# A change to a kernel

A Trainium2 kernel in raw Bass. Each change is traced through the code before it is run; then its result is given, and at the end why.

## The inputs

From the reference program:

~~~python
D_MODEL = 2048
BATCH = 1
SEQ = 256
DEPTH = 2
DEC_BATCH = 8
DEC_SEQ = 4
PAST_LEN = 2048
PAGE_SIZE = 128
N_MIXERS = 2
HEAD_SIZE = 64
N_HEADS = D_MODEL // HEAD_SIZE
DECAY_LORA = max(32, int(round(D_MODEL ** 0.5 * 1.8 / 32)) * 32)
AAA_LORA = max(32, int(round(D_MODEL ** 0.5 * 1.8 / 32)) * 32)
MV_LORA = max(32, int(round(D_MODEL ** 0.5 * 1.3 / 32)) * 32)
GATE_LORA = max(32, int(round(D_MODEL ** 0.8 * 0.6 / 32)) * 32)
GN_EPS = 64e-5
LN_EPS = 1e-5
POOL_WINDOWS = (2, 4, 8, 16)
POOL_GROUPS = len(POOL_WINDOWS)
POOL_GROUP_WIDTH = D_MODEL // POOL_GROUPS
POOL_BUF = max(POOL_WINDOWS) - 1
D_FF = int(math.ceil(8 * D_MODEL / 3 / 256)) * 256
ALPHA = (2 * DEPTH) ** 0.25
BETA = (8 * DEPTH) ** -0.25
N_RWKV = (DEPTH + N_MIXERS - 1) // N_MIXERS
N_POOL = DEPTH // N_MIXERS
kernel_name = "rwkv7_pool_interleaved_deepnorm_step"
_drawn_inputs = setup_inputs
def setup_inputs(seed: int = 0) -> dict:
    key = jax.random.key(seed)
    ks = iter(jax.random.split(key, 40))
    nrm = lambda shape, s: jax.random.normal(next(ks), shape, jnp.float32) * s
    D, H, N = D_MODEL, N_HEADS, HEAD_SIZE
    G, W = POOL_GROUPS, POOL_GROUP_WIDTH
    nv = max(N_RWKV - 1, 1)
    return {
        "x_prompt": nrm((BATCH, SEQ, D), 1.0),
        "x_sample": nrm((DEC_BATCH, DEC_SEQ, D), 1.0),
        "state_wkv": nrm((N_RWKV, DEC_BATCH, H, N, N), 0.3),
        "state_shift": nrm((N_RWKV, DEC_BATCH, D), 1.0),
        "state_pool": nrm((N_POOL, DEC_BATCH, POOL_BUF, D), 1.0),
        "ln_g": 1.0 + nrm((DEPTH, 2, D), 0.05),
        "ln_b": nrm((DEPTH, 2, D), 0.02),
        "rw_mu": jax.random.uniform(next(ks), (N_RWKV, 6, D), jnp.float32),
        "rw_wr": nrm((N_RWKV, D, D), D ** -0.5),
        "rw_wk": nrm((N_RWKV, D, D), D ** -0.5),
        "rw_wv": nrm((N_RWKV, D, D), D ** -0.5),
        "rw_wo": nrm((N_RWKV, D, D), D ** -0.5 * BETA),
        "rw_w0": jax.random.uniform(next(ks), (N_RWKV, D), jnp.float32, -3.0, 1.0),
        "rw_w1": nrm((N_RWKV, D, DECAY_LORA), D ** -0.5),
        "rw_w2": nrm((N_RWKV, DECAY_LORA, D), 0.1 * DECAY_LORA ** -0.5),
        "rw_a0": nrm((N_RWKV, D), 0.1),
        "rw_a1": nrm((N_RWKV, D, AAA_LORA), D ** -0.5),
        "rw_a2": nrm((N_RWKV, AAA_LORA, D), 0.3 * AAA_LORA ** -0.5),
        "rw_v0": nrm((nv, D), 0.1),
        "rw_v1": nrm((nv, D, MV_LORA), D ** -0.5),
        "rw_v2": nrm((nv, MV_LORA, D), 0.3 * MV_LORA ** -0.5),
        "rw_g1": nrm((N_RWKV, D, GATE_LORA), D ** -0.5),
        "rw_g2": nrm((N_RWKV, GATE_LORA, D), GATE_LORA ** -0.5),
        "rw_kk": 0.85 + nrm((N_RWKV, D), 0.05),
        "rw_ka": 1.0 + nrm((N_RWKV, D), 0.05),
        "rw_rk": nrm((N_RWKV, H, N), 0.1),
        "rw_gn_g": 1.0 + nrm((N_RWKV, D), 0.05),
        "rw_gn_b": nrm((N_RWKV, D), 0.02),
        "pool_w": nrm((N_POOL, G, W, W), W ** -0.5 * BETA),
        "pool_scale": 1.0 + nrm((N_POOL, D), 0.1),
        "ffn_w_in": nrm((DEPTH, D, 2 * D_FF), D ** -0.5),
        "ffn_w_down": nrm((DEPTH, D_FF, D), D_FF ** -0.5 * BETA),
    }
def setup_inputs(seed=0):
    import zlib
    import numpy as np
    out = dict(_drawn_inputs(seed))
    spreads = {}
    factors = {'rw_w1': 5.821, 'rw_w2': 5.273, 'rw_kk': 12.206, 'rw_gn_g': 5.953, 'rw_gn_b': 21.806}
    for name, (base, spread) in spreads.items():
        noise = np.random.default_rng([zlib.crc32(name.encode()), seed]).standard_normal(out[name].shape)
        drawn = base * np.exp(spread * noise) if base else spread * noise
        out[name] = jnp.asarray(drawn.astype(out[name].dtype))
    for name, factor in factors.items():
        out[name] = (out[name] * factor).astype(out[name].dtype)
    return out
~~~

## The kernel

This version passes the check below. Parts that the changes do not touch are left out, as marked.

~~~python
from contextlib import ExitStack
import numpy as np
import concourse.bass as bass
from concourse import mybir
F32 = mybir.dt.float32
F32R = mybir.dt.float32r
ACT = mybir.ActivationFunctionType
ALU = mybir.AluOpType
D = 2048
SEQ = 256
NSEQ, NSTEP = 8, 4
NS = NSEQ * NSTEP
T = SEQ + NS
HN = 64
H = D // HN
FF = 5632
P = 128
KC = D // P
# ... lines 19 to 28 left out
CH = 64
SLAB = dict(first=4, ffn0=24, pool=176, ffn1=180)
OUT = dict(first=0, o=20, ffn0=36, pool=156, ffn1=172)
FFN_SLABS, FFN_OUTS = 76, 60
# ... lines 33 to 41 left out
GATE, EARLY = 2, 3
UNITS = [("gate", u, 0) for u in range(6)] + [("early", m, a) for m in range(KC) for a in range(EARLY)]
UNITS += [("gate", u, 0) for u in (6, 7)] + [("late", m, 0) for m in range(KC)]
AHEAD, SLOTS = 3, 6
MU_ROW = dict(r=0, w=1, k=2, v=3, a=4, g=5)
PCOL = dict(w0=96, a0=112, k_k=128, k_a=144, r_k=160, gn_g=176, gn_b=192, scale=208, ln_g=256, ln_b=320)
def shape_constants():
# ... lines 49 to 62 left out
    half = lambda m: np.tile(m, (2, 1))
# ... lines 64 to 69 left out
    inv = np.ones((4, 16), np.float32)
    for g in range(4):
        w = 2 << g
        inv[g] = w / np.minimum(w, np.arange(16) + 1).astype(np.float32)
# ... lines 74 to 79 left out
    inv = np.concatenate([np.tile(inv.reshape(1, 64), (P, 1)), sel.reshape(P, 128)], 1)
    return perm, wkv, inv.astype(np.float32)
NW = P + 8 * CH + 64 + 8 + T + 1
class Chain:
    def __init__(self, eng, sem, per=0):
        self.eng, self.sem, self.per, self.i, self.n = eng, sem, per, 0, 0
    def turn(self, i):
# ... lines 87 to 92 left out
def build(nc, x_prompt, x_sample, state_wkv, state_shift, state_pool, ln_g, ln_b, rw_mu, rw_wr, rw_wk, rw_wv,
# ... lines 94 to 97 left out
    with ctx:
# ... lines 99 to 116 left out
        OMU = at("OMU", [P, 96], F32, after("PAR"))
        CP = at("CP", [P, 4 * P], F32, after("OMU"))
# ... lines 119 to 121 left out
        MH = [None, None]
        ML = [None, None]
        MH[0] = at("MH0", [P, KC, T], F32R, after("LHL"))
        ML[0] = at("ML0", [P, KC, T], F32R, after("MH0"))
        MH[1] = at("MH1", [P, KC, T], F32R, after("ML0"))
        ML[1] = at("ML1", [P, KC, T], F32R, after("MH1"))
        R = at("R", [P, KC, T], F32, after("ML1"))
        XX = at("XX", [P, KC, T], F32, after("R"))
        assert base + after("XX") <= nc.sbuf_usable_end, (base, after("XX"), nc.sbuf_usable_end)
        PR, PH, PL = [], [], []
# ... lines 132 to 156 left out
        TILES = dict(
            UT=[P, 2 * NS], K=[P, T], V=[P, T], SG=[P, T], A=[P, T], KK=[P, T], RKP=[P, T], BON=[P, T],
            S0N=[P, 4, P], S0T=[P, NSEQ, HN],
            AR=[P, 2, T], BK=[P, 2 * T],
            CS=[P, T], CSX=[P, T], PC=[P, T],
            TOK=[P, 2, 4, P], TS=[P, 3, HN],
# ... lines 163 to 169 stand in the diff
            pass
        pairs = []
        for b in range(2):
# ... lines 173 to 205 left out
        PS = [ctx.enter_context(nc.psum_tensor(f"PS{i}", [P, 512], F32)) for i in range(8)]
# ... lines 207 to 227 left out
        D0, D1 = PS[6], PS[7]
        def one(t, c):
            return t[:, bass.ds(c, 1), :].rearrange("p a t -> p (a t)")
        def chunk(z, i):
            return 2 * i + z.b
        def par(name, c):
            return PAR[:, bass.ds(PCOL[name] + c, 1)]
# ... lines 235 to 262 left out
        pc_used = sem("pc_used")
# ... lines 264 to 276 left out
        hid_self = sem("hid_self")
        stores = sem("stores")
# ... lines 279 to 293 stand in the diff
                self.sem, self.steps, self.n, self.at = sem(f"{name}_pair{b}"), steps, len(steps), 0
            def done(self, ins, step):
                assert self.steps[self.at % self.n] == step, (step, self.steps[self.at % self.n])
                self.at += 1
                ins.then_inc(self.sem, 1)
# ... lines 299 to 301 left out
        for b, z in enumerate(pairs):
            z.pe, z.dve, z.act = Steps("pe", PE_STEPS, b), Steps("dve", DVE_STEPS, b), Steps("act", ACT_STEPS, b)
            z.npe, z.ndve, z.nact = (Steps("norm_" + n, steps, b) for n, steps in NORM_STEPS.items())
            z.dpe, z.ddve, z.dact = (Steps("dense_" + n, DENSE_STEPS[n], b) for n in ("pe", "dve", "act"))
            z.s0in, z.stored, z.store_done = sem(f"s0in{b}"), sem(f"stored{b}"), sem(f"store_done{b}")
        xkept = sem("xkept")
        xback = sem("xback")
# ... lines 309 to 326 stand in the diff
            for letter in order:
                if letter == "U":
# ... lines 329 to 364 left out
        ln = {n: sem("ln_" + n) for n in ("x", "mean", "cen", "sq", "var", "sd", "rstd", "scaled", "done", "lo", "sum", "pairs")}
        HALVED = {0: 0, 2: KC}
        st = {n: sem("st_" + n) for n in ("x", "c", "cm", "fix", "shift", "sq", "tree", "all", "mean", "off", "cen", "d2", "var",
# ... lines 368 to 381 left out
        def _(sp):
# ... lines 383 to 406 left out
            def fetch(p):
                for j in range(PIECES):
                    slot = j % 3
                    sp.wait_ge(pc_lo, p * PIECES + (j + 1))
                    cs = bass.ds(p * P, P)
# ... lines 412 to 429 left out
            for e, (kind, m, a) in enumerate(UNITS):
# ... lines 431 to 433 left out
                else:
                    k0 = a if kind == "early" else EARLY
# ... lines 436 to 463 left out
            for q in range(4):
                cs = slice(q * 512, (q + 1) * 512)
# ... lines 466 to 572 left out
        def _(pe):
            def three(out, wh, wl, xh, xl, first, last):
                pe.matmul(out, wh, xh, start=first, stop=False)
                pe.matmul(out, wh, xl, start=False, stop=False)
                return pe.matmul(out, wl, xh, start=False, stop=last)
# ... lines 578 to 623 left out
            hr = [slice(0, HN), slice(HN, P)]
            def flat(t):
                return t.rearrange("p a b -> p (a b)")
            def await_step(steps, step, i, turn=0):
                value = steps.value(step, i, turn)
                if not isinstance(i, int):
                    value = pe.to_reg(value)
                    pe.wait_ge(const_in, 16)
                pe.wait_ge(steps.sem, value)
            def pair(z, p, i, part, done):
                PA, PB, PC = z.B
                blocks = [(t, h, r) for t in range(2) for h in range(2) for r in range(2)]
                def norm(step):
                    if done is None:
                        return
# ... lines 639 to 644 stand in the diff
                        z.npe.done(pe.matmul(PC[:, 0:T], HEADAVG, z.YT, start=True, stop=True), "var")
                if part == DENSE:
                    def ready(steps, step, turn=0):
                        await_step(steps, step, i, turn)
                    def arrived(j):
                        pe.wait_ge(pc_lo, p * PIECES + (j + 4))
                    other = pairs[1 - z.b]
                    ago = z.b - 1
                    def columns(bank, j, k0, xh, xl):
                        arrived(j)
                        slot = j % 3
                        for k in range(4):
# ... lines 657 to 681 stand in the diff
                        yield
                    yield
                    return
                if part == NORM:
# ... lines 686 to 699 left out
                def per_head(bank, col, lhs, rhs):
                    for q in hr:
                        x = rhs(q)
                        n = x.shape[1] * (x.shape[2] if len(x.shape) > 2 else 1)
                        ins = pe.matmul(bank[q, col:col + n], lhs(q), x, start=True, stop=True)
                    return ins
                if part == FRONT:
# ... lines 707 to 712 stand in the diff
                    yield
                    norm("var")
                    yield
                    await_step(z.ndve, "cen", i, -1)
                    await_step(z.nact, "var", i, -1)
                    await_step(z.act, "s0t", i)
                    await_step(z.dact, "v", i)
                    await_step(z.dve, "feats", i)
                    feats = [z.AR[:, 0, :], z.BF[:, :], z.BK[:, z.KF_AT:2 * T], z.V]
# ... lines 722 to 731 left out
                    await_step(z.act, "tok", i)
# ... lines 733 to 742 left out
                for lv in LEVELS[part]:
                    await_step(z.dve, f"turn{lv - 1}" if lv else "turn", i)
# ... lines 745 to 750 left out
                    if lv == 2:
                        await_step(z.act, "qt", i)
                        for b in range(NSEQ):
                            for h in range(2):
                                ins = pe.matmul(PA[hr[h], 320 + b * 8:320 + (b + 1) * 8], z.S0T[hr[h], b, :], z.WR[hr[h], b, :],
# ... lines 756 to 761 stand in the diff
                    if lv == 4:
                        await_step(z.dve, "snw2", i)
                        for b in range(4):
                            ins = pe.transpose(PA[:, b * P:(b + 1) * P], z.UVX[:, 2 * b:2 * b + 2, :], IDN)
                    z.pe.done(ins, f"x{lv}")
                    yield
                    if lv == 0:
                        await_step(z.dve, "masks", i)
                    await_step(z.dve, f"x{lv}", i)
                    ins = blockwise(PB, 0, lambda q, u: z.XL[q, u, :], lambda q, u: z.TT[q, 1, u, :])
                    if lv == 0:
                        ins = per_head(PB, 256, lambda q: z.XL[q, 4, :], lambda q: z.TT[q, 1, 4, :])
                    if lv == 1:
# ... lines 775 to 781 stand in the diff
                    yield
                if part == FRONT:
                    return
                await_step(z.act, "mv", i)
# ... lines 786 to 795 left out
                col = lambda t, r: slice(t * P + r * CH, t * P + (r + 1) * CH)
                def state(c):
                    t, rr = c // 2, hr[c % 2]
# ... lines 799 to 805 left out
                for t in range(2):
                    for h in range(2):
                        pe.matmul(PA[hr[h], t * P:(t + 1) * P], z.TOK[:, t, 3, hr[h]], z.KR[:, t, h, :], start=t == 0,
                                  stop=False)
                yield
                for c in range(1, 4):
# ... lines 812 to 834 stand in the diff
            weave("D" * PHASES[DENSE], pair, (0, 0, DENSE))
            pe.wait_ge(wkv_const, 16)
            def units():
                bank = [D0, D1]
                n = 0
                def take_output(n):
                    if n < 2:
                        pe.wait_ge(pairs[1].dact.sem, pairs[1].dact.value("v", KC // 2 - 1))
                    else:
                        pe.wait_ge(*evicted(n - 2))
                for e, (kind, m, a) in enumerate(UNITS):
                    pe.wait_ge(pc_lo, 3 + ALL + e + 1)
                    slot = e % SLOTS
                    if kind == "gate":
                        for c in range(2):
                            take_output(n)
                            for k in range(2):
                                cs = slice((2 * k + c) * P, (2 * k + c + 1) * P)
# ... lines 853 to 857 left out
                        ins.then_inc(pc_used, 1)
# ... lines 859 to 861 left out
                    k0 = 4 * (EARLY if kind == "late" else a)
                    if first:
                        take_output(n)
                    pe.wait_ge(ygl_ready, k0 + 4)
# ... lines 866 to 868 left out
                    ins.then_inc(pc_used, 1)
# ... lines 870 to 876 left out
            def layer_norm(k):
                if k == 2:
                    mean_of(range(13, KC))
                else:
                    pe.wait_ge(ln["x"], KC)
                    pe.matmul(PS[4][:, 0:T], AVG, SUM[:, :], start=True, stop=True).then_inc(ln["mean"], 1)
# ... lines 883 to 908 left out
            def ffn(layer, lnk):
                for g in range(2):
                    s0 = SLAB[f"ffn{layer}"] + g * FFN_SLABS
# ... lines 912 to 945 left out
                    def outputs(i, js):
                        for j in js:
# ... lines 948 to 951 left out
                            for k in range(HH2):
                                kk = (j % 2) * HH2 + k
# ... lines 954 to 1017 left out
        def _(act):
# ... lines 1019 to 1041 left out
            def low_rank(j, n, rows, f):
                act.wait_ge(slab_used, SLAB["first"] + 2 + n + 1)
                if j >= 2:
                    act.wait_ge(lhl_ready, j - 1)
                act.activation(R[0:rows, 14 + j % 2, :], PS[n % 4][0:rows, 0:T], f).then_inc(lh_ready, 1)
                act.wait_ge(lh_ready, j + 1)
                act.activation(LHH[0:rows, j, :], R[0:rows, 14 + j % 2, :], ACT.Copy).then_inc(lhh_ready, 1)
            def last_mix(c):
                if c % 4 == 0:
                    act.wait_ge(*place_given("v", c))
                act.activation(MIXV[:, c, :], X[:, c, 1:T + 1], ACT.Copy,
                               scale=OMU[:, MU_ROW["v"] * KC + c:MU_ROW["v"] * KC + c + 1]).then_inc(tm_ready, 1)
# ... lines 1054 to 1059 left out
            for n, name in enumerate(FIRST):
# ... lines 1061 to 1069 left out
                else:
# ... lines 1071 to 1079 left out
                    act.activation(R[:, c, :], PS[n % 4][:, 0:T], ACT.Copy).then_inc(out_free, 1)
            hr = [slice(0, HN), slice(HN, P)]
            def flat(t):
                return t.rearrange("p a b -> p (a b)")
            def unit_hi(e):
                if e < len(UNITS):
                    slot = e % SLOTS
                    act.wait_ge(*landed(e))
                    act.wait_ge(pc_used, free_after(e))
                    act.activation(PH[slot][:, :], PR[slot][:, :], ACT.Copy).then_inc(pc_hi, 1)
            def piece_hi(p, j):
# ... lines 1091 to 1094 left out
                slot, round = j % 3, j // 3
                per = 64 if slot == 1 else 48
                act.wait_ge(pc_landed[slot], p * per + ((16, 48, 64)[round] if slot == 1 else 16 * round + 16))
                act.wait_ge(pc_used, p * PIECES + (j + 1))
                rows, n = (DL, 2 * P) if j == 4 else (P, 512)
                act.activation(PH[slot][0:rows, 0:n], PR[slot][0:rows, 0:n], ACT.Copy).then_inc(pc_hi, 1)
            def pair(z, p, i, part, done):
                PA, PB, PC = z.B
                def await_step(steps, step, turn=0):
                    act.wait_ge(steps.sem, steps.value(step, i, turn))
                def norm(step):
                    if done is None:
                        return
                    if step == "sq":
                        act.wait_ge(z.ndve.sem, z.ndve.value("cen", done))
                        z.nact.done(act.activation(z.YT, one(R, chunk(z, done)), ACT.Square), "sq")
                    if step == "var":
                        act.wait_ge(z.npe.sem, z.npe.value("var", done))
                        z.nact.done(act.activation(z.YT, PC[:, 0:T], ACT.Copy, bias=GN_EPS), "var")
                    if step == "sd":
# ... lines 1115 to 1121 stand in the diff
                            await_step(z.dve, "feats", -1)
                            if not isinstance(i, int) or i:
                                act.wait_ge(z.ndve.sem, z.ndve.value("norm", i, -2))
# ... lines 1125 to 1140 stand in the diff
                        if ph in slots:
                            piece_hi(p, slots[ph])
                        yield
# ... lines 1144 to 1154 left out
                if part == FRONT:
                    await_step(z.dve, "csx")
# ... lines 1157 to 1162 left out
                    await_step(z.pe, "s0")
# ... lines 1164 to 1166 left out
                    await_step(z.pe, "tok")
# ... lines 1168 to 1175 left out
                for lv in LEVELS[part]:
                    if lv == 1:
                        await_step(z.pe, "x1")
                        act.activation(z.MVS[:, :], PA[:, 128:128 + HN], ACT.Copy)
                        act.activation(z.WR[:, :, 4:8], z.AR[:, 1, SEQ:T].rearrange("p (b t) -> p b t", b=NSEQ), ACT.Copy)
# ... lines 1181 to 1186 stand in the diff
                    yield
                    if lv == 1:
                        await_step(z.pe, "t1")
                        z.act.done(act.activation(z.QT[:, :], PA[:, 224:224 + NS], ACT.Copy), "qt")
# ... lines 1191 to 1197 left out
                for r in range(2):
                    act.activation(z.WT[:, :, r * CH:(r + 1) * CH],
                                   (PB, PC)[r][:, 0:128].rearrange("p (t s) -> p t s", t=2), ACT.Copy)
                act.activation(z.U[0:CH, 0, :], PA[0:CH, 0:P], ACT.Copy)
                z.act.done(act.activation(flat(z.Q[:, :, :]), PA[:, 0:256], ACT.Copy), "q")
# ... lines 1203 to 1211 stand in the diff
            piece_hi(0, 0)
            piece_hi(0, 1)
            begun = pair(pairs[0], 0, 0, DENSE, None)
# ... lines 1215 to 1224 left out
            def units():
                unit_hi(2)
                n = 0
                for e in range(len(UNITS) + 1):
                    unit_hi(e + AHEAD)
                    if e:
                        kind, m, a = UNITS[e - 1]
                        if kind == "gate":
                            for c in range(2 * m, 2 * m + 2):
                                act.wait_ge(yg_ready, c + 1)
                                act.activation(MH[0][:, c, :], R[:, c, :], ACT.Copy).then_inc(ygh_ready, 1)
                        if kind == "early" and a == EARLY - 1:
                            act.wait_ge(pc_used, 3 + ALL + e)
                            act.activation(OP[:, m, :], (D0, D1)[m % 2][:, 0:T], ACT.Copy).then_inc(early_ready, 1)
# ... lines 1239 to 1246 left out
            def third_hi(s0):
                act.wait_ge(raw_landed[2], 16 * (s0 // 4 + 1))
                if s0 == SLAB["ffn1"]:
                    act.wait_ge(pl["lo"], 4)
                act.activation(W3H[:, :], RAW[:, 2, :], ACT.Copy).then_inc(hi_ready, 1)
            def layer_norm(k):
                for q in range(4):
                    act.wait_ge(ln["cen"], 4 * (k // 2) + q + 1)
                    if q == 0:
                        act.activation(LNS[:, 1, 0:1], IDN[:, 0:1], ACT.Sqrt)
                    act.activation(SQ[:, 4 * q:4 * q + 4, :], X[:, 4 * q:4 * q + 4, 1:T + 1], ACT.Square)\
                       .then_inc(ln["sq"], 1)
                third_hi(SLAB["ffn0"] if k == 0 else SLAB["ffn1"])
                act.wait_ge(ln["var"], k // 2 + 1)
                act.activation(LNS[:, 0, :], PS[5][:, 0:T], ACT.Copy, bias=LN_EPS).then_inc(ln["sd"], 1)
# ... lines 1262 to 1269 left out
            def ffn(layer, n_after):
                for g in range(2):
                    s0 = SLAB[f"ffn{layer}"] + g * FFN_SLABS
# ... lines 1273 to 1387 left out
        def _(dve):
# ... lines 1389 to 1406 left out
            for c in range(KC):
# ... lines 1408 to 1413 left out
                if c % 4 == 3:
                    cs = slice(c - 3, c + 1)
# ... lines 1416 to 1435 left out
            def low_rank(j, rows):
                dve.wait_ge(lhh_ready, j + 1)
                dve.tensor_tensor(LHL[0:rows, j, :], R[0:rows, 14 + j % 2, :], LHH[0:rows, j, :].bitcast(F32),
                                  ALU.subtract).then_inc(lhl_ready, 1)
                dve.sem_inc(out_free, 1)
# ... lines 1441 to 1465 left out
            hr = [slice(0, HN), slice(HN, P)]
            def unit_lo(e):
                if e < len(UNITS):
                    slot = e % SLOTS
# ... lines 1470 to 1472 left out
            def piece_lo(p, j):
# ... lines 1474 to 1477 left out
                slot = j % 3
# ... lines 1479 to 1482 left out
            def pair(z, p, i, part, done):
                PA, PB, PC = z.B
                def await_step(steps, step, turn=0):
                    dve.wait_ge(steps.sem, steps.value(step, i, turn))
                def link(ins, step):
                    z.dve.done(ins, step)
                    await_step(z.dve, step)
                def norm(step):
                    if done is None:
                        return
                    c = chunk(z, done)
                    y = one(R, c)
                    def linked(ins, step):
                        z.ndve.done(ins, step)
                        dve.wait_ge(z.ndve.sem, z.ndve.value(step, done))
                    if step == "cen":
                        dve.wait_ge(z.npe.sem, z.npe.value("mean", done))
                        dve.wait_ge(z.dve.sem, z.dve.value("yout", done))
                        z.ndve.done(dve.tensor_tensor(y, y, PB[:, 0:T], ALU.subtract), "cen")
# ... lines 1502 to 1519 stand in the diff
                    return
                if part == NORM:
                    norm("cen")
# ... lines 1523 to 1534 left out
                if part == FRONT:
                    await_step(z.dact, "sg")
                    link(dve.tensor_tensor_scan(z.CS[:, :], NOTSTART, z.SG, 0.0, ALU.mult, ALU.add), "cs")
                    z.dve.done(dve.tensor_tensor(z.CSX[:, :], z.CS[:, :], z.SG, ALU.subtract), "csx")
                    norm("cen")
                    await_step(z.dact, "a")
                    link(dve.tensor_scalar(z.RKP, z.A, -1.0, par("k_a", p), ALU.add, ALU.mult), "kt")
                    link(dve.scalar_tensor_tensor(out=z.K, in0=z.RKP, scalar=1.0, in1=z.K, op0=ALU.add,
# ... lines 1543 to 1552 stand in the diff
                    dve.tensor_tensor(z.BF[:, :], z.BF[:, :], z.CS[:, :], ALU.mult)
# ... lines 1554 to 1559 stand in the diff
                        return (PA, PB)[h][:, 256 * f:256 * (f + 1)].rearrange("p (t n s) -> p t n s", t=2, n=2)[:, :, n, :]
                    def strict(to, f, h):
                        return dve.tensor_tensor(to[:, h:4:2, :], products(f, h, 0), bcast(M_CHUNK, 2), ALU.mult)
                    def diagonal(to, f, h):
                        four = [P, 2, 2, CH]
                        return dve.tensor_tensor(to[:, :, h, :].rearrange("p t (j s) -> p t j s", j=2),
                                                 products(f, h, 1).unsqueeze(2).broadcast_to(four),
                                                 M_INCL.rearrange("p (j s) -> p j s", j=2).unsqueeze(1).broadcast_to(four),
                                                 ALU.mult)
# ... lines 1569 to 1588 stand in the diff
                for lv in LEVELS[part]:
                    await_step(z.pe, f"x{lv}")
                    n = 4 if lv else 5
# ... lines 1592 to 1606 stand in the diff
                    if lv < 4:
                        await_step(z.dve, f"t{lv}")
                        z.dve.done(turned(4), f"turn{lv}")
                    if lv == 2:
                        await_step(z.dve, "utc")
# ... lines 1612 to 1624 left out
                await_step(z.pe, "s0c")
                z.dve.done(dve.tensor_scalar(z.ST[:, 1, :], PC[:, 384:384 + HN], z.PC[:, CH - 1:CH], None, ALU.mult),
                           "st0")
                yield
                for c in range(1, 4):
# ... lines 1630 to 1650 stand in the diff
                mu = PAR[:, MU_ROW["v"] * KC + c:MU_ROW["v"] * KC + c + 1]
                to = MIXV[:, c, :]
                dve.wait_ge(tm_ready, 4 + c + 1)
                dve.scalar_tensor_tensor(out=to[:, 0:SEQ], in0=X[:, c, 0:SEQ], scalar=mu, in1=to[:, 0:SEQ],
                                         op0=ALU.mult, op1=ALU.add)
                dve.scalar_tensor_tensor(out=to[:, SEQ:T], in0=XPS[:, c, :], scalar=mu, in1=to[:, SEQ:T],
                                         op0=ALU.mult, op1=ALU.add).then_inc(mt_ready, 1)
# ... lines 1658 to 1673 left out
            def units():
# ... lines 1675 to 1679 left out
                for e in range(len(UNITS) + 2):
# ... lines 1681 to 1685 left out
                    if 0 < e <= len(UNITS):
                        kind, m, a = UNITS[e - 1]
                        if kind == "gate":
                            for c in range(2 * m, 2 * m + 2):
                                z = pairs[c % 2]
                                dve.wait_ge(z.ndve.sem, z.ndve.value("done", c // 2))
                                if c % 2:
                                    dve.wait_ge(pc_used, 3 + ALL + e)
# ... lines 1694 to 1697 left out
                        if kind == "late":
                            dve.wait_ge(pc_used, 3 + ALL + e)
# ... lines 1700 to 1703 left out
                    if 0 <= b < 4:
                        cs = slice(4 * b, 4 * b + 4)
# ... lines 1706 to 1715 left out
                dve.wait_ge(z.ndve.sem, z.ndve.value("done", KC // 2 - 1))
# ... lines 1717 to 1771 left out
                    dve.tensor_tensor(four(q), four(q), every(CMS[:, 0, :]), ALU.subtract).then_inc(st["cen"], 1)
# ... lines 1773 to 1795 left out
            def ffn(layer, n_after):
                for g in range(2):
                    s0 = SLAB[f"ffn{layer}"] + g * FFN_SLABS
# ... lines 1799 to 1873 left out
            link = Chain(dve, pl["self"])
# ... lines 1875 to 1914 left out
                    dve.scalar_tensor_tensor(out=X[:, n, 1:T + 1], in0=PS[m][:, 0:T], scalar=par("scale", n),
                                             in1=X[:, n, 1:T + 1], op0=ALU.mult, op1=ALU.add).then_inc(out_free, 1)
# ... lines 1917 to 1969 left out
~~~

## The check

Each version is built for the chip and then run in the instruction-level simulator with its race detector on. The run must end, and the outputs must be finite and agree with the reference within bounds. A version can fail by a data race, a semaphore race, a deadlock, NaN or inf, wrong values, a read of memory that it has not written, or a refusal by the build. The simulator fills memory that was never written with NaN and refuses most reads of bytes that still belong to an earlier tile.

## Change 1, to the kernel above

~~~diff
--- before.py
+++ after.py
@@ -163,7 +163,7 @@
             RB=[P, 2, 2, P], KA=[P, 4, CH], KR=[P, 2, 2, P], LT=[P, 5, CH],
             TT=[P, 2, 5, CH], XL=[P, 5, CH],
             WR=[P, NSEQ, 8], QT=[P, NS], MVS=[P, HN], YS=[P, NS],
-            ST=[P, 2, HN], SPD=[P, HN], SOP=[P, HN])
+            ST=[P, 4, HN], SPD=[P, HN], SOP=[P, HN])
         SHARED = dict(MV=("BK", 4 * T, [P, 4, HN]), WT=("CS", 0, [P, 2, P]), Q=("CSX", 0, [P, 4, HN]),
                       U=("BK", 0, [P, 2, P]), UVX=("S0N", 0, [P, NSEQ, HN]), SOS=("S0N", 0, [P, 4, P]))
         class Tiles:
@@ -279,15 +279,15 @@
         final_stores = sem("final_stores")
         levels = [f"{n}{lv}" for lv in range(5) for n in ("x", "t")]
         later = [f"{n}{c}" for c in range(1, 4) for n in ("u", "s")]
-        PE_STEPS = (["s0", "tok", "prod"] + levels + ["q", "s0c"] + later + ["y"])
-        DVE_STEPS = (["cs", "csx", "kt", "kt2", "bfa", "rkp", "feats", "sm", "tit", "ti", "turn", "masks"]
+        PE_STEPS = (["s0", "tok", "prod"] + levels + ["q", "s0c"] + later + ["y", "fin"])
+        DVE_STEPS = (["cs", "csx", "kt", "kt2", "bfa", "feats", "rkp", "sm", "tit", "ti", "turn", "masks"]
                      + ["x0", "t0", "turn0", "x1", "t1", "turn1", "x2", "t2", "utc", "turn2", "uvx"]
                      + ["x3", "t3", "snw", "turn3", "snw2", "x4", "t4", "bonv", "st0"]
-                     + [f"{n}{c}" for c in range(1, 4) for n in ("spd", "u", "st")]
-                     + ["yr", "yout"])
-        ACT_STEPS = ["decays", "s0t", "tok", "wr", "qt", "sos", "mv", "q", "sop"]
-        DENSE_STEPS = dict(pe=["w", "kn"], act=["k", "kk", "sq", "sg", "a", "root", "v"], dve=["inv", "unit"])
-        NORM_STEPS = dict(pe=["mean", "var"], dve=["cen", "rstd", "norm", "scale", "done"], act=["sq", "var", "sd"])
+                     + [f"{n}{c}" for c in range(1, 4) for n in ("u", "st")]
+                     + ["yout"])
+        ACT_STEPS = ["decays", "s0t", "tok", "wr", "qt", "ys", "sos", "mv", "q", "spd1", "spd2", "spd3", "yr", "sop"]
+        DENSE_STEPS = dict(pe=["w", "kn"], act=["k", "kk", "sq", "sg", "a", "root", "v"], dve=["inv0", "inv1", "unit"])
+        NORM_STEPS = dict(pe=["mean", "var"], dve=["cen", "rstd", "norm", "done"], act=["sq", "var", "sd"])
         class Steps:
             def __init__(self, name, steps, b):
                 assert len(set(steps)) == len(steps)
@@ -309,18 +309,18 @@
         XKEEP = nc.dram_tensor("x_keep", [P, KC, T], F32, kind="Internal").ap()
         FRONT, BACK, NORM, DENSE = 0, 1, 2, 3
         LEVELS = [range(3), range(3, 5)]
-        PHASES = [11, 13, 5, 11]
-        ORDER = {"pe": "FDBDFBFDBFDBFDDFBDBFBDBFBFBDBFBDBDF", "dve": "FBFDFDBDBDFBDFFBDBFBBDFBDBDFBDFDBBF",
-                 "act": "FBFBDDFDDFDBBFDBDFBFBDBDFBFBFDDFBBB"}
+        PHASES = [11, 13, 5, 12]
+        ORDER = {"pe": "FDBDFBFDBFBDFFBDFBDFBDFBDFBDFBDBBDBD", "dve": "FBFDFDBDBDFBFFFBDFBDFBDFBDDFBDFBBBDBD",
+                 "act": "FBDFBDFDBFBDDFFBFBFDBFBDDFBDFBDBBBDD"}
         TAIL = {"pe": ("UFUBBUUFUBFUUFBUBFUBUUFUUFBUFUBUBUUFUBUUBUUBUFBUFU",
                        "BNUNBBBNBBNBBUNBUBUBBB",
                        "UNUUUUNUUNNN"),
-                "dve": ("UUFBUUUBFUBUFUUBFBFUFUBUUFUBFUBUUUUFBBUUBUUBFUUUFB",
-                       "NBBBBUNUBNBNBBNBBBBBU",
-                       "UUUUUNUUNNNUUUUUUN"),
-                "act": ("UUFUUBUBFUUFUUBBBUBFUFBUUBUBFUUFUFUUBUBUFUUFUFUUBUB",
-                       "NBUBUBNBBBNBNUBBUUBNBBUB",
-                       "NUUUNUUUUNUNN")}
+                "dve": ("UUFBUUUBFUBUFUUBFFBFUFUBUUFUBFUBUUUUFBBUUBUUBFUUUFB",
+                        "NBBBBUNUBNBNBBNBBBBBU",
+                        "UUUUUNUUNNNUUUUUUN"),
+                "act": ("UUFUUBUBFUUFUUBBBUBFUFUBUUBUBFUUFUFUUBUBUUFUUFUFBBUUU",
+                        "NBUBBNBBBNBNBBBNBUBB",
+                        "NUUUUUUUNUUUUNUNN")}
         def weave(order, program, *parts, units=None):
             running = {"FBND"[part]: program(pairs[b], 2 * i + b, i, part, normed[0] if normed else None)
                        for b, i, part, *normed in parts}
@@ -639,6 +639,7 @@
                     y = one(R, chunk(z, done))
                     if step == "mean":
                         await_step(z.dve, "yout", done)
+                        await_step(z.act, "yr", done)
                         z.npe.done(pe.matmul(PB[:, 0:T], HEADAVG, y, start=True, stop=True), "mean")
                     if step == "var":
                         await_step(z.nact, "sq", done)
@@ -657,25 +658,37 @@
                             ins = three(bank[:, 0:T], PH[slot][:, k * P:(k + 1) * P], PL[slot][:, k * P:(k + 1) * P],
                                         xh[:, k0 + k, :], xl[:, k0 + k, :], k0 + k == 0, k0 + k == KC - 1)
                         ins.then_inc(pc_used, 1)
+                    def half(bank, j, k0, part, xh, xl):
+                        if part == 0:
+                            arrived(j)
+                        slot = j % 3
+                        for k in (2 * part, 2 * part + 1):
+                            ins = three(bank[:, 0:T], PH[slot][:, k * P:(k + 1) * P], PL[slot][:, k * P:(k + 1) * P],
+                                        xh[:, k0 + k, :], xl[:, k0 + k, :], k0 + k == 0, k0 + k == KC - 1)
+                        if part == 1:
+                            ins.then_inc(pc_used, 1)
                     def low_rank(bank, n):
                         return three(bank[:, 0:T], PH[1][0:DL, n * P:(n + 1) * P], PL[1][0:DL, n * P:(n + 1) * P],
                                      LHH[0:DL, n, :], LHL[0:DL, n, :], True, True)
                     ready(other.dact, "root", ago)
                     for j in range(4):
                         columns(D0, j, 4 * j, MH[1], ML[1])
+                        if j == 3:
+                            ready(other.dact, "v", ago)
+                            arrived(4)
+                            z.dpe.done(low_rank(D1, 0), "w")
                         yield
-                    ready(other.dact, "v", ago)
-                    arrived(4)
-                    z.dpe.done(low_rank(D1, 0), "w")
-                    yield
                     ready(z.dact, "sq")
                     low_rank(D0, 1).then_inc(pc_used, 1)
-                    yield
                     ready(z.dact, "sg")
                     if isinstance(p, int) and p == 0:
                         pe.wait_ge(mixlo_ready, MIXED)
-                    for j in range(5, 9):
-                        columns(D1, j, 4 * (j - 5), MH[0], ML[0])
+                    columns(D1, 5, 0, MH[0], ML[0])
+                    yield
+                    for j in range(6, 9):
+                        half(D1, j, 4 * (j - 5), 0, MH[0], ML[0])
+                        yield
+                        half(D1, j, 4 * (j - 5), 1, MH[0], ML[0])
                         if j == 6:
                             ready(z.dact, "a")
                             z.dpe.done(pe.matmul(D0[:, 0:T], HEADS, z.YT, start=True, stop=True), "kn")
@@ -707,6 +720,7 @@
                     norm("mean")
                     pe.wait_ge(z.s0in, 64 * i + 64)
                     await_step(z.dve, "yout", i, -1)
+                    await_step(z.act, "yr", i, -1)
                     for b in range(4):
                         ins = pe.transpose(PA[:, b * P:(b + 1) * P], z.S0N[:, b, :], IDN)
                     z.pe.done(ins, "s0")
@@ -756,6 +770,7 @@
                                                 start=True, stop=True)
                     if lv == 3:
                         await_step(z.dve, "uvx", i)
+                        await_step(z.act, "ys", i)
                         for h in range(2):
                             ins = pe.matmul(PA[hr[h], :], z.TS[hr[h], 1, :], z.UVX[hr[h], :, :],
                                             start=True, stop=True)
@@ -775,7 +790,7 @@
                         await_step(z.act, "wr", i)
                         ins = per_head(PA, 224, lambda q: z.MVS[q, :], lambda q: z.TT[q, 1, 4, 0:NS])
                     if lv == 2:
-                        ins = per_head(PA, 256, lambda q: z.UT[q, :], lambda q: CP[q, q])
+                        ins = per_head(PB, 256, lambda q: z.UT[q, :], lambda q: CP[q, q])
                     if lv == 4:
                         ins = blockwise(PC, 256, lambda q, u: z.KA[q, u, :], lambda q, u: z.TOK[q, u // 2, 3, hr[u % 2]])
                     z.pe.done(ins, f"t{lv}")
@@ -812,23 +827,26 @@
                     t, rr = c // 2, hr[c % 2]
                     await_step(z.dve, f"st{c - 1}", i)
                     for h in range(2):
-                        ins = pe.matmul((PB, PC)[h][rr, 448:512], z.WT[hr[h], t, rr], z.ST[hr[h], c % 2, :],
+                        ins = pe.matmul((PB, PC)[h][rr, 448:512], z.WT[hr[h], t, rr], z.ST[hr[h], c, :],
                                         start=True, stop=True)
                     z.pe.done(ins, f"u{c}")
-                    for h in range(2):
-                        pe.matmul(PA[hr[h], col(t, c % 2)], z.ST[hr[h], c % 2, :],
-                                  z.AR[hr[h], 1, c * CH:(c + 1) * CH], start=False, stop=False)
+                    if c == 3:
+                        for d in range(1, 4):
+                            for h in range(2):
+                                pe.matmul(PA[hr[h], col(d // 2, d % 2)], z.ST[hr[h], d, :],
+                                          z.AR[hr[h], 1, d * CH:(d + 1) * CH], start=False, stop=False)
                     yield
                     await_step(z.dve, f"u{c}", i)
                     z.pe.done(state(c), f"s{c}")
                     if c == 3:
                         for t in range(2):
                             for h in range(2):
-                                pe.matmul(PA[hr[h], t * P:(t + 1) * P], z.U[:, t, hr[h]], z.RB[:, t, h, :],
-                                          start=False, stop=t == 1)
+                                ins = pe.matmul(PA[hr[h], t * P:(t + 1) * P], z.U[:, t, hr[h]], z.RB[:, t, h, :],
+                                                start=False, stop=t == 1)
+                        z.pe.done(ins, "y")
                     yield
                 await_step(z.dve, "st3", i)
-                z.pe.done(per_head(PC, 128, lambda q: z.ST[q, 0, :], lambda q: CP[q, q]), "y")
+                z.pe.done(per_head(PC, 128, lambda q: z.ST[q, 0, :], lambda q: CP[q, q]), "fin")
                 yield
             pe.wait_ge(lhl_ready, 4)
             pe.wait_ge(out_free, 4 + len(FIRST))
@@ -1115,7 +1133,7 @@
                         act.wait_ge(z.nact.sem, z.nact.value("var", done))
                         z.nact.done(act.activation(z.YT, z.YT, ACT.Sqrt), "sd")
                 if part == DENSE:
-                    slots = {0: 2, 1: 3, 2: 4, 3: 5, 4: 6, 6: 7, 7: 8, 8: 9, 9: 10}
+                    slots = {0: 2, 1: 3, 2: 4, 3: 5, 4: 6, 5: 7, 7: 8, 9: 9, 11: 10}
                     for ph in range(PHASES[DENSE]):
                         if ph == 4:
                             act.wait_ge(pc_used, p * PIECES + 7)
@@ -1125,16 +1143,15 @@
                             z.dact.done(act.activation(z.K, D0[:, 0:T], ACT.Copy), "k")
                             z.dact.done(act.activation(z.KK, D0[:, 0:T], ACT.Copy, scale=par("k_k", p)), "kk")
                             z.dact.done(act.activation(z.YT, D0[:, 0:T], ACT.Square, scale=par("k_k", p)), "sq")
-                        if ph == 5:
                             await_step(z.dpe, "w")
                             z.dact.done(act.activation(z.SG, D1[:, 0:T], ACT.Sigmoid, bias=par("w0", p)), "sg")
-                        if ph == 6:
+                        if ph == 5:
                             act.wait_ge(pc_used, p * PIECES + 8)
                             z.dact.done(act.activation(z.A, D0[:, 0:T], ACT.Sigmoid, bias=par("a0", p)), "a")
-                        if ph == 8:
+                        if ph == 7:
                             await_step(z.dpe, "kn")
                             z.dact.done(act.activation(z.YT, D0[:, 0:T], ACT.Sqrt), "root")
-                        if ph == 10:
+                        if ph == 11:
                             act.wait_ge(pc_used, p * PIECES + 12)
                             await_step(z.dve, "bonv", -1)
                             z.dact.done(act.activation(z.V, D1[:, 0:T], ACT.Copy), "v")
@@ -1181,6 +1198,11 @@
                         z.act.done(act.activation(z.WR[:, :, 0:4],
                                                   PA[:, 192:192 + NS].rearrange("p (b t) -> p b t", b=NSEQ),
                                                   ACT.Copy), "wr")
+                    if lv == 2:
+                        await_step(z.dve, "x2")
+                        z.act.done(act.activation(z.YS[:, :].rearrange("p (b t) -> p b t", b=NSEQ),
+                                                  PA[:, 320:384].rearrange("p (b n) -> p b n", b=NSEQ)[:, :, 4:8],
+                                                  ACT.Copy), "ys")
                     if lv == 4:
                         await_step(z.pe, "x4")
                         z.act.done(act.activation(flat(z.SOS[:, :, :]), PA[:, :], ACT.Copy), "sos")
@@ -1203,9 +1225,14 @@
                 yield
                 yield
                 for c in range(1, 4):
-                    yield
-                    yield
-                await_step(z.pe, "y")
+                    await_step(z.dve, f"st{c - 1}")
+                    z.act.done(act.activation(z.SPD[:, :], z.ST[:, c, :], ACT.Copy,
+                                              scale=z.PC[:, (c + 1) * CH - 1:(c + 1) * CH]), f"spd{c}")
+                    yield
+                    yield
+                await_step(z.dve, "yout")
+                z.act.done(act.activation(one(R, p)[:, 0:SEQ], PA[:, 0:SEQ], ACT.Copy), "yr")
+                await_step(z.pe, "fin")
                 act.wait_ge(z.store_done, i + 1)
                 z.act.done(act.activation(z.SOP[:, :], PC[:, 128:128 + HN], ACT.Copy), "sop")
                 yield
@@ -1502,18 +1529,21 @@
                     if step == "rest":
                         dve.wait_ge(z.nact.sem, z.nact.value("sd", done))
                         linked(dve.reciprocal(z.YT, z.YT), "rstd")
-                        linked(dve.tensor_tensor(y, y, z.YT, ALU.mult), "norm")
-                        linked(dve.tensor_scalar(y, y, par("gn_g", c), par("gn_b", c), ALU.mult, ALU.add), "scale")
-                        z.ndve.done(dve.tensor_tensor(y, y, z.BON, ALU.add), "done")
+                        linked(dve.scalar_tensor_tensor(out=y, in0=y, scalar=par("gn_g", c), in1=z.YT, op0=ALU.mult,
+                                                        op1=ALU.mult), "norm")
+                        z.ndve.done(dve.scalar_tensor_tensor(out=y, in0=y, scalar=par("gn_b", c), in1=z.BON, op0=ALU.add,
+                                                             op1=ALU.add), "done")
                 if part == DENSE:
-                    slots = {0: 2, 1: 3, 2: 4, 3: 5, 4: 6, 6: 7, 7: 8, 8: 9, 9: 10}
+                    slots = {0: 2, 1: 3, 2: 4, 3: 5, 4: 6, 5: 7, 7: 8, 10: 9, 11: 10}
                     for ph in range(PHASES[DENSE]):
                         if ph in slots:
                             piece_lo(p, slots[ph])
+                        if ph == 8:
+                            await_step(z.dact, "root")
+                            z.ddve.done(dve.reciprocal(z.YT[:, 0:T // 2], z.YT[:, 0:T // 2]), "inv0")
                         if ph == 9:
-                            await_step(z.dact, "root")
-                            z.ddve.done(dve.reciprocal(z.YT, z.YT), "inv")
-                            await_step(z.ddve, "inv")
+                            z.ddve.done(dve.reciprocal(z.YT[:, T // 2:T], z.YT[:, T // 2:T]), "inv1")
+                            await_step(z.ddve, "inv1")
                             z.ddve.done(dve.scalar_tensor_tensor(out=z.KK, in0=z.YT, scalar=1e12, in1=z.KK, op0=ALU.min,
                                                                  op1=ALU.mult), "unit")
                         yield
@@ -1543,10 +1573,9 @@
                                                   op1=ALU.mult), "kt2")
                     await_step(z.ddve, "unit")
                     z.dve.done(dve.tensor_tensor(z.BF[:, :], z.KK, z.A, ALU.mult), "bfa")
-                    link(dve.scalar_tensor_tensor(out=z.RKP, in0=one(R, p), scalar=par("r_k", p), in1=z.K,
-                                                  op0=ALU.mult, op1=ALU.mult), "rkp")
                     yield
                     await_step(z.act, "decays")
+                    await_step(z.dve, "bfa")
                     dve.scalar_tensor_tensor(out=z.AR[:, 0, :], in0=z.KK, scalar=-1.0, in1=z.CSX[:, :], op0=ALU.mult,
                                              op1=ALU.mult)
                     dve.tensor_tensor(z.AR[:, 1, :], one(R, p), z.PC[:, :], ALU.mult)
@@ -1554,6 +1583,8 @@
                     dve.tensor_tensor(z.BK[:, T:T + NS], z.K[:, SEQ:T], z.CS[:, SEQ:T], ALU.mult)
                     z.dve.done(dve.tensor_tensor(z.BK[:, z.KF_AT:2 * T], z.K[:, 0:SEQ], z.CS[:, 0:SEQ], ALU.mult), "feats")
                     yield
+                    z.dve.done(dve.scalar_tensor_tensor(out=z.RKP, in0=one(R, p), scalar=par("r_k", p), in1=z.K,
+                                                        op0=ALU.mult, op1=ALU.mult), "rkp")
                     yield
                     await_step(z.pe, "prod")
                     def products(f, h, n):
@@ -1569,20 +1600,19 @@
                     strict(z.LT, 0, 0)
                     strict(z.LT, 0, 1)
                     z.dve.done(dve.tensor_tensor(z.LT[:, 4, :], PC[:, 0:64], MS_PROD, ALU.mult), "sm")
-                    strict(z.KA, 1, 0)
                     await_step(z.dve, "sm")
                     z.dve.done(dve.tensor_tensor(z.TT[:, 1, :, :], z.LT[:, :, :], bcast(M_ONE, 5), ALU.mult), "tit")
-                    strict(z.KA, 1, 1)
+                    strict(z.KA, 1, 0)
                     await_step(z.dve, "tit")
                     z.dve.done(dve.tensor_tensor(z.TT[:, 1, :, :], z.TT[:, 1, :, :], bcast(IDC, 5), ALU.add), "ti")
-                    diagonal(z.RB, 0, 0)
+                    strict(z.KA, 1, 1)
                     await_step(z.dve, "ti")
                     z.dve.done(turned(5), "turn")
+                    yield
+                    diagonal(z.RB, 0, 0)
                     diagonal(z.RB, 0, 1)
                     diagonal(z.KR, 1, 0)
                     z.dve.done(diagonal(z.KR, 1, 1), "masks")
-                    yield
-                    norm("rest")
                     yield
                 was = PA[:, 320:384].rearrange("p (b n) -> p b n", b=NSEQ)
                 seqs = lambda t: t.rearrange("p (b t) -> p b t", b=NSEQ)
@@ -1592,15 +1622,17 @@
                     if lv == 2:
                         await_step(z.act, "qt")
                         dve.tensor_tensor(seqs(z.UT[:, 0:NS]), was[:, :, 0:4], seqs(z.QT[:, :]), ALU.add)
-                        dve.tensor_copy(seqs(z.YS[:, :]), was[:, :, 4:8])
                     z.dve.done(dve.tensor_tensor(z.XL[:, 0:n, :], PC[:, 0:n * CH].rearrange("p (u t) -> p u t", u=n),
                                                  bcast(M_LEVEL[lv], n), ALU.mult), f"x{lv}")
                     yield
+                    if lv == 0:
+                        norm("rest")
+                        yield
                     await_step(z.pe, f"t{lv}")
                     transposed = z.TT[:, 1, 0:n, :].rearrange("p u t -> p (u t)")
                     z.dve.done(dve.tensor_tensor(transposed, PB[:, 0:n * CH], transposed, ALU.add), f"t{lv}")
                     if lv == 2:
-                        z.dve.done(dve.tensor_tensor(z.TS[:, 2, :], PA[:, 256:256 + HN], z.TS[:, 2, :], ALU.add), "utc")
+                        z.dve.done(dve.tensor_tensor(z.TS[:, 2, :], PB[:, 256:256 + HN], z.TS[:, 2, :], ALU.add), "utc")
                     if lv == 3:
                         z.dve.done(dve.tensor_tensor(z.UVX[:, :, :], PA[:, :].rearrange("p (b v) -> p b v", b=NSEQ),
                                                      z.S0T[:, :, :], ALU.add), "snw")
@@ -1630,21 +1662,19 @@
                     t, r = c // 2, c % 2
                     rr = hr[r]
                     end = z.PC[:, (c + 1) * CH - 1:(c + 1) * CH]
-                    await_step(z.dve, f"st{c - 1}")
-                    z.dve.done(dve.tensor_scalar(z.SPD[:, :], z.ST[:, r, :], end, None, ALU.mult), f"spd{c}")
                     await_step(z.pe, f"u{c}")
                     for h in range(2):
                         ins = dve.tensor_tensor(z.U[rr, t, hr[h]], (PB, PC)[h][rr, 448:512], z.Q[rr, 2 * t + h, :], ALU.add)
                     z.dve.done(ins, f"u{c}")
                     yield
                     await_step(z.pe, f"s{c}")
-                    await_step(z.dve, f"spd{c}")
-                    z.dve.done(dve.scalar_tensor_tensor(out=z.ST[:, (c + 1) % 2, :], in0=PC[:, 384:384 + HN],
+                    await_step(z.act, f"spd{c}")
+                    z.dve.done(dve.scalar_tensor_tensor(out=z.ST[:, (c + 1) % 4, :], in0=PC[:, 384:384 + HN],
                                                         scalar=end, in1=z.SPD[:, :], op0=ALU.mult, op1=ALU.add),
                                f"st{c}")
                     yield
                 await_step(z.pe, "y")
-                z.dve.done(dve.tensor_scalar(one(R, p)[:, 0:SEQ], PA[:, 0:256], 1.0, None, ALU.mult), "yr")
+                await_step(z.act, "ys")
                 z.dve.done(dve.tensor_tensor(one(R, p)[:, SEQ:T], PA[:, 256:256 + NS], z.YS[:, :], ALU.add), "yout")
                 yield
             def last_mix(c):
~~~

### Trace

1. Hunks in order.
 - `ST` grows from 2 to 4 slots of `HN`.
 - Steps move: PE adds `fin`. DVE puts `rkp` after `feats` and drops `spd*` and `yr`. ACT gains `ys`, `spd1..3`, `yr`. `inv` splits into two, and norm `scale` goes.
 - `PHASES[DENSE]` becomes 12, `ORDER` is new, and `TAIL` changes for DVE and ACT.
 - PE: `mean` and `s0` also wait `yr`; DENSE is split into halves; x3 waits `ys`; the UT product goes to PB; the output matmuls on `ST` move to c = 3; `y` comes earlier.
 - ACT: dense phases move, and `ys`, `spd{c}` and `yr` are added.
 - DVE: the norm is fused, reciprocal is halved, `rkp`, the masks and `norm("rest")` move, and `utc` reads PB.

2. `ST` slots. `st0` writes ST[1]; at c=1,2,3 DVE writes `(c + 1) % 4` = 2,3,0, and PE's `u{c}` reads ST[c] after `st{c-1}`. At c=3 the loop d=1..3 reads ST[1], ST[2], ST[3], all written once `st2` is in. `fin` reads ST[0] after `st3`. The next turn's `st0` overwrites ST[1] after PE's new `s0c`, which is behind the old reads. ST[0] is rewritten only after the next `s3`, later than `fin` on PE. The growth is 512 bytes per partition per pair; the total cannot be formed from the printed lines.

3. Is the accumulation in PA still right? The d products go to `col(d // 2, d % 2)` with start=False, later than before but before the last U products. The group was opened earlier with `start=t == 0`, and no new first matmul enters PA in between. An addition only changes order. `y` is incremented on the last U/RB matmul; matmuls complete in program order, so it covers all of PA.

4. `SPD` now crosses engines. ACT writes it after `st{c-1}`; DVE reads it after `spd{c}` and increments `st{c}`, which the next ACT write awaits. On the next pair `spd1` waits `st0`, later than the old `st3`. Its scale `z.PC` column was written by ACT's own `decays`, and the DVE wait comes long after `feats`, which itself followed `decays`. An ACTIVATE takes a [P,1] scale.

5. R and PA at the end. DVE waits `y` and `ys`, reads PA 256:288, and increments `yout`; only then does ACT read PA 0:256 (`yr`). So the two engines never read bank PA together. PE's next PA write, `s0`, waits `yr` at turn -1. The mean matmul waits `yr`, and DVE's `cen` waits `mean`. `fin` writes PC while PA is read, a different bank. The next PC write, `var`, waits ACT's `sq`, behind `sop` in ACT's order.

6. `ys`. At level 2 DVE reads PA for UT before `x2`; ACT waits `x2`, then reads PA 320:384. Meanwhile PE runs t2. The old version wrote PA 256 there, which would have collided; the new line uses `per_head(PB, 256, ...)`. DVE reads PB 0:256 and 256:320 after `t2`. PE's x3 into PA waits `ys`, and PB is next written at t3 after `x3`. YS itself is rewritten after `x2` of the next turn, past DVE's `yout`. Left-out DVE lines around `uvx` are not judged.

7. `rkp` after `feats`: may ACT overwrite `z.K` too early? ACT's dense phase 4 waits `feats` at -1, which no longer covers the K read. `value("norm", i, -2)` covers it for i ≥ 2, as norm follows `rkp` on DVE. For i = 1 that wait asks for nothing. Another chain exists: the same phase waits `pc_used` ≥ p*9+7, PE's piece 3, which waited `arrived(3)` on `pc_lo`. That `pc_lo` increment is in DVE's dense part for the next chunk, woven after the finished front of this pair, so behind `rkp` on the FIFO queue. The K write is ordered.

8. The removed link also served BF. `await_step(z.dve, "bfa")` replaces it ahead of the in-place BF multiply and, being cumulative, covers `kt2`. RKP's value at `rkp` is unchanged, as nothing printed rewrites R or K between.

9. Masks after `turn`. PE may start x0 early. It was so before: `turn` preceded `masks`, and PE waits `masks` before t0 into PB. PA's first later write is at level 1, behind t0. KA is still complete before `turn`.

10. Norm. (y·g)·rstd, then (y+b)+BON, is the same formula. `norm` is linked before `done`; YT is last read at `norm`, the step ACT's guard names. BON's next write sits in the back part, near `bonv`, later than level 0.

11. Dense pieces. After piece j `pc_used` is 3+j+1: phase 4 asks 7 (j=3), phase 5 asks 8 (j=4), phase 11 asks 12 (j=8). `half` increments once, on part 1. `w` into D1 waits the other pair's `v`. Piece 5 into D1 waits `sg`. `kn` into D0 waits `a`, and D0's next use waits `root`. `inv0` and `inv1` cover YT 0:144 and 144:288, and the wait on `inv1` includes both.

12. Can the new orders deadlock? ACT's string holds 11 F, 13 B, 12 D. DVE's front now yields 12 times, and its string has 12 F. ACT's B7 (`spd1`, place 21) needs DVE's B6 at place 19, behind DVE D5, whose piece 6 needs ACT D5 at place 13. ACT's F10 (`ys`, place 26) needs DVE F11 at place 28; before it stand DVE D8 and D9, needing ACT D8 at 25 (piece 8, root), and `st1`, needing `spd1` at 21. ACT's B11 (place 32) needs DVE's B10, which asks `spd2`, place 27. ACT's B13 at 34 needs `yout` at DVE 36, behind DVE D11, which asks ACT D10 at 31. No cycle appears. The phase numbers inside left-out parts are inferred, and the tail strings were not walked fully.

13. Weighing. The riskiest new accesses are ACT's read of PA at `ys`, closed by the move to PB and by `await_step(z.act, "ys", i)`, and `rkp`'s late read of K, closed through `pc_lo` and `pc_used`. No fault was found; the remaining doubt is the tail orders and the hidden lines. The forecast is a pass.

Verdict before the run: it passes the check (chance of passing: 82 in 100).

### Result

The version passed the check. It also gave the right result on a Trainium2 chip.

## Why change 1 passed

A near version failed with a data race:

~~~text
PsumBankConflict: PSUM bank conflict (core 0): PE WRITE(PS0) and the earlier Activation READ(PS0) both use PSUM bank 0, partitions 0-31, and nothing orders them: the earlier instruction is Activation instruction #216 and engine PE is only synchronized with Activation instructions through #215.
Prior Instruction I-14574 : ACT Activation wait:S[dve_pair0]>=58 out=[dt.float32@YS_0_117_set:[[32, 128], [1, 32]]] in=[dt.float32@PS0_set+324:[[512, 128], [8, 8], [1, 4]], 0, 1, 0] func=ActivationFunctionType.Copy  update:S[act_pair0]++1
[cut]
~~~

From that version to this one:

~~~diff
--- before.py
+++ after.py
@@ -319,7 +319,7 @@
                         "NBBBBUNUBNBNBBNBBBBBU",
                         "UUUUUNUUNNNUUUUUUN"),
-                "act": ("UUFUUBUBFUUFUUBBBUBFUFUBUUBUBFUUFUFUUBUBUUFUUFUFUUBUB",
-                        "NBUBUBNBBBNBNUBBUUBNBBUB",
-                        "NUUUNUUUUNUNN")}
+                "act": ("UUFUUBUBFUUFUUBBBUBFUFUBUUBUBFUUFUFUUBUBUUFUUFUFBBUUU",
+                        "NBUBBNBBBNBNBBBNBUBB",
+                        "NUUUUUUUNUUUUNUNN")}
         def weave(order, program, *parts, units=None):
             running = {"FBND"[part]: program(pairs[b], 2 * i + b, i, part, normed[0] if normed else None)
@@ -771,4 +771,5 @@
                     if lv == 3:
                         await_step(z.dve, "uvx", i)
+                        await_step(z.act, "ys", i)
                         for h in range(2):
                             ins = pe.matmul(PA[hr[h], :], z.TS[hr[h], 1, :], z.UVX[hr[h], :, :],
@@ -790,5 +791,5 @@
                         ins = per_head(PA, 224, lambda q: z.MVS[q, :], lambda q: z.TT[q, 1, 4, 0:NS])
                     if lv == 2:
-                        ins = per_head(PA, 256, lambda q: z.UT[q, :], lambda q: CP[q, q])
+                        ins = per_head(PB, 256, lambda q: z.UT[q, :], lambda q: CP[q, q])
                     if lv == 4:
                         ins = blockwise(PC, 256, lambda q, u: z.KA[q, u, :], lambda q, u: z.TOK[q, u // 2, 3, hr[u % 2]])
@@ -1632,5 +1633,5 @@
                     z.dve.done(dve.tensor_tensor(transposed, PB[:, 0:n * CH], transposed, ALU.add), f"t{lv}")
                     if lv == 2:
-                        z.dve.done(dve.tensor_tensor(z.TS[:, 2, :], PA[:, 256:256 + HN], z.TS[:, 2, :], ALU.add), "utc")
+                        z.dve.done(dve.tensor_tensor(z.TS[:, 2, :], PB[:, 256:256 + HN], z.TS[:, 2, :], ALU.add), "utc")
                     if lv == 3:
                         z.dve.done(dve.tensor_tensor(z.UVX[:, :, :], PA[:, :].rearrange("p (b v) -> p b v", b=NSEQ),
~~~

The riskiest new access is ACT's `ys` copy out of PA, which DVE made before. DVE's copy stood before its `x2` increment, so PE's wait on `x2` covered it. ACT now starts after that same `x2`, while PE is released into t2.

Two lines keep PE off the bank. The UT product goes to PB (`per_head(PB, 256, ...)`, read by `utc` from `PB[:, 256:256 + HN]`). Also, x3 into PA is preceded by `await_step(z.act, "ys", i)`.

The near version had neither. Its message names the ACT read into `YS_0` at `PS0_set+324`, which is column 320 plus 4, after `dve_pair0>=58`. The DVE list has 39 steps and `x2` is its 19th, and Pool's `sem_inc` starts the semaphore at 39, so 58 is `x2` of pair 0's first turn. PE was synchronized only through ACT #215, one short of the read at #216. The PE instruction is not named; likely it is t2's write at PA 256, the first after `x2`.

The columns differ, but the rule goes by bank and partitions: the message says so, and the Trainium skill's PSUM page says two engines in one bank and quadrant at once raise a collision, even at disjoint columns. At the turn's end, ACT's `yr` waits `yout`, and `s0` and `mean` wait `yr`.

The trace in hindsight. Step 6 decided it: it names both the move to PB and the `ys` wait before x3, and says the write at PA 256 "would have collided", which the near version's message bears out as the likely pair.

Recounted: 512 bytes per pair, `pc_used` targets 7, 8 and 12, the 144 split, 11, 13 and 12 letters for ACT, and every place quoted in step 12.

Step 4 (who writes `z.PC`), step 7 (the `piece_lo` body and the value of `PIECES`), step 10 (where BON is written) and step 12 (hidden phase positions, tails not fully walked) rested on left-out lines or inference. The pass settles the doubts over space and the tail orders; the chip result is also right.

To carry over. When a PSUM read moves to another engine and starts on the same step that releases PE, check each later PE write to that bank, at any column, for a wait on the new reader or a move to another bank.
